# A change to a kernel

A Trainium2 kernel in raw Bass. Each change is traced through the code before it is run; then its result is given, and at the end why.

## The inputs

From the reference program:

~~~python
D_MODEL = 1024
BATCH = 1
SEQ = 1024
DEPTH = 1
DEC_BATCH = 8
DEC_SEQ = 8
PAST_LEN = 256
PAGE_SIZE = 128
CONV_WIDTH = D_MODEL // 2
SB_HEADS = 8
SB_HEAD_DIM = 64
SB_WIDTH = SB_HEADS * SB_HEAD_DIM
KSIZE = 3
D_FF = 2816
PLE_DIM = 256
Q_BLOCK = 128
EPS = 1e-6
SB_BIAS_INIT = -6.0
IN_SIZES = [CONV_WIDTH] * 3 + [SB_WIDTH] * 3 + [D_MODEL] * 2
N_IN = sum(IN_SIZES)
IN_SPLITS = np.cumsum(IN_SIZES)[:-1].tolist()
kernel_name = "gated_shortconv_stickbreaking_convffn_decode_step"
_drawn_inputs = setup_inputs
def setup_inputs(seed: int = 0) -> dict:
    key = jax.random.key(seed)
    ks = iter(jax.random.split(key, 40))
    f32 = jnp.float32
    n_pages = PAST_LEN // PAGE_SIZE
    n_used = DEC_BATCH * n_pages
    n_pool = n_used + n_used // 4
    def nrm(shape, scale=1.0):
        return jax.random.normal(next(ks), shape, f32) * scale
    def gain(shape):
        return 1.0 + 0.05 * jax.random.normal(next(ks), shape, f32)
    x_prompt = nrm((BATCH, SEQ, D_MODEL))
    x_sample = nrm((DEC_BATCH, DEC_SEQ, D_MODEL))
    cache_k = nrm((DEPTH, n_pool, PAGE_SIZE, SB_HEADS, SB_HEAD_DIM))
    cache_v = nrm((DEPTH, n_pool, PAGE_SIZE, SB_HEADS, SB_HEAD_DIM))
    state_conv = nrm((DEPTH, DEC_BATCH, KSIZE - 1, CONV_WIDTH))
    state_ffn_conv = nrm((DEPTH, DEC_BATCH, KSIZE - 1, 2 * D_FF))
    page_table = jax.random.permutation(next(ks), n_pool)[:n_used].reshape(DEC_BATCH, n_pages).astype(jnp.int32)
    p_prompt = nrm((DEPTH, BATCH, SEQ, PLE_DIM))
    p_sample = nrm((DEPTH, DEC_BATCH, DEC_SEQ, PLE_DIM))
    return {
        "x_prompt": x_prompt, "x_sample": x_sample,
        "cache_k": cache_k, "cache_v": cache_v,
        "state_conv": state_conv, "state_ffn_conv": state_ffn_conv,
        "page_table": page_table, "p_prompt": p_prompt, "p_sample": p_sample,
        "g_pre_mix": gain((DEPTH, D_MODEL)),
        "w_in": nrm((DEPTH, D_MODEL, N_IN), D_MODEL ** -0.5),
        "w_conv_a": nrm((DEPTH, KSIZE, CONV_WIDTH), KSIZE ** -0.5),
        "w_a": nrm((DEPTH, CONV_WIDTH, D_MODEL), CONV_WIDTH ** -0.5),
        "w_b": nrm((DEPTH, SB_WIDTH, D_MODEL), SB_WIDTH ** -0.5),
        "sb_bias": SB_BIAS_INIT + nrm((DEPTH, SB_HEADS), 0.1),
        "w_o": nrm((DEPTH, D_MODEL, D_MODEL), D_MODEL ** -0.5),
        "g_post_mix": gain((DEPTH, D_MODEL)),
        "g_pre_ffn": gain((DEPTH, D_MODEL)),
        "w_up": nrm((DEPTH, D_MODEL, 2 * D_FF), D_MODEL ** -0.5),
        "w_conv_f": nrm((DEPTH, KSIZE, 2 * D_FF), KSIZE ** -0.5),
        "b_conv_f": nrm((DEPTH, 2 * D_FF), 0.01),
        "w_down": nrm((DEPTH, D_FF, D_MODEL), D_FF ** -0.5),
        "g_post_ffn": gain((DEPTH, D_MODEL)),
        "w_ple": nrm((DEPTH, PLE_DIM, D_MODEL), PLE_DIM ** -0.5),
        "g_ple_gate": gain((DEPTH, D_MODEL)),
        "w_ple_gate": nrm((DEPTH, D_MODEL, D_MODEL), D_MODEL ** -0.5),
        "g_post_ple": gain((DEPTH, D_MODEL)),
    }
def setup_inputs(seed=0):
    import zlib
    import numpy as np
    out = dict(_drawn_inputs(seed))
    spreads = {}
    factors = {'sb_bias': 8.0, 'b_conv_f': 7.739, 'g_ple_gate': 5.719}
    for name, (base, spread) in spreads.items():
        noise = np.random.default_rng([zlib.crc32(name.encode()), seed]).standard_normal(out[name].shape)
        drawn = base * np.exp(spread * noise) if base else spread * noise
        out[name] = __import__('jax').numpy.asarray(drawn.astype(out[name].dtype))
    for name, factor in factors.items():
        out[name] = (out[name] * factor).astype(out[name].dtype)
    return out
~~~

## The kernel

This version passes the check below. Parts that the changes do not touch are left out, as marked.

~~~python
from contextlib import ExitStack, contextmanager
import concourse.bass as bass
from concourse import mybir
F32 = mybir.dt.float32
F32R = mybir.dt.float32r
I32 = mybir.dt.int32
ALU = mybir.AluOpType
ACT = mybir.ActivationFunctionType
ds = bass.ds
P = 128
D = 1024
KD = D // P
SEQ = 1024
NB, NT = 8, 8
NS = NB * NT
TOK = SEQ + NS
GROUPS = [(0, 384), (384, 384), (768, 320)]
NG = 3
BLK = SEQ // P
# ... lines 20 to 24 left out
PAGES = 2
# ... lines 26 to 28 left out
UW = SEQ + 2 + NB * (NT + 2)
US = SEQ + 2
GAINS = ["g_pre_mix", "g_post_mix", "g_pre_ffn", "g_post_ffn", "g_ple_gate", "g_post_ple"]
STEPS = [(h, qh, kb) for h in range(2) for qh in range(2) for kb in range(4 * qh + 3, -1, -1)]
NPS = len(STEPS)
NSTEP = NPS + 1
SAMPLE = NPS
SLOTS = NSTEP + 3
# ... lines 37 to 43 stand in the diff
def step_shape(s):
    if s == SAMPLE:
        return 0, 384, True, True, True
    h, qh, kb = STEPS[s]
    q0 = max(kb * P, qh * 512)
    return q0 - qh * 512, qh * 512 + 512 - q0, kb >= 4 * qh, kb == 4 * qh + 3, kb == 0
COMPS = [s for s in range(NSTEP) if not step_shape(s)[4]]
# ... lines 51 to 57 stand in the diff
    return ends
ENDS = job_ends()
LAST_UP = NC4 * 10 + 8 + 8 + 4 + 60 - 1
XHI1 = 2 * NC4 + KD * NG
XHI2 = XHI1 + KD * NG + NFF + 2 * NG
class Count:
    def __init__(self):
        self.base, self.turn = 0, None
    def at(self, d=0):
        v = self.base + d
        return v if self.turn is None else v + self.turn
    def step(self, k=1):
        self.base += k
        return self.at()
# ... lines 72 to 74 left out
        before = {c: c.base for c in adds}
# ... lines 76 to 82 left out
        c.base = before[c] + n * per
def build(nc, inp, out, gate_spill):
    with ExitStack() as ctx:
# ... lines 86 to 89 left out
        def at(name, shape, offset, dt=F32):
            size = 4
            for x in shape[1:]:
                size *= x
            assert BASE + offset + size <= TOP, (name, offset + size)
            return nc.alloc_sbuf_tensor_at(name, shape, dt, offset=BASE + offset)
# ... lines 96 to 98 left out
            def take(self, name, shape, dt=F32):
                size = 4
                for x in shape[1:]:
                    size *= x
                t = at(name, shape, self.p, dt)
                self.p += (size + 31) // 32 * 32
                assert self.p <= self.end, (name, self.p, self.end)
                return t
        ACTS = 8 * TOK * 4
        R1, R2, R3 = 0, 2 * ACTS, 4 * ACTS
        RTOP = TOP - BASE
# ... lines 110 to 118 left out
        ple = at("ple", [P, KD, TOK], R1 + ACTS)
# ... lines 120 to 130 left out
        rs = a.take("rs", [P, TOK])
# ... lines 132 to 143 left out
        qbd = a.take("qbd", [P, NB, 2, NT])
        R3T = a.p
        a = Region(R3T, RTOP)
        ss = a.take("ss", [P, TOK])
        sq = [a.take(f"sq{i}", [P, 384]) for i in range(2)]
        tmp = [a.take(f"tmp{i}", [P, 384]) for i in range(2)] + [at("tmp2", [P, 384], (RTOP - 384 * 4) // 32 * 32)]
        NORM = a.p
        ms, rt, t1 = (a.take(n, [P, TOK]) for n in ("ms", "rt", "t1"))
        xn2s = a.take("xn2s", [NS, D])
        trif, compf = a.take("trif", [P, P]), a.take("compf", [P, P])
        gnat = a.take("gnat", [6 * KD, P])
        brow = a.take("brow", [1, 8])
        a = Region(R2 + ACTS, R3)
        qT, kT, vT = (a.take(n, [P, TOK]) for n in ("qT", "kT", "vT"))
        pk = at("pk", [P, 2, 4, P], a.p - TOK * 4)
        vn = a.take("vn", [P, BLK + 1, P])
        pkT = a.take("pkT", [P, PAGES * NB * P])
        a2 = Region(R3T, RTOP)
        pv = a2.take("pv", [P, PAGES * NB, P])
        uc = a2.take("uc", [P, UW])
        tm1 = a.take("tm1", [P, 384])
        stg = [a2.take(f"stg{i}", [P, 384]) for i in range(NG)]
        z = [a2.take(f"z{i}", [P, 512]) for i in range(3)]
        tt = [a2.take(f"tt{i}", [P, 512]) for i in range(2)]
        lh = [a2.take(f"lh{i}", [P, 512], F32R) for i in range(2)]
        ll = [a2.take(f"ll{i}", [P, 512], F32R) for i in range(2)]
        aa = [a.take(f"aa{i}", [P, 512]) for i in range(2)]
        cwr = a.take("cwr", [2 * NB + 3, P])
# ... lines 172 to 178 stand in the diff
        mb = [a.take(f"mb{i}", [P, 384]) for i in range(3)]
        a = Region(NORM, RTOP)
        ug, uv = a.take("ug", [P, UW]), a.take("uv", [P, UW])
        cg = a.take("cg", [P, TOK])
        a = Region(a.p, RTOP)
        cv = a.take("cv", [P, TOK])
# ... lines 185 to 188 left out
        a = Region(NORM + 2 * TOK * 4, RTOP)
        pl, ph = a.take("pl", [P, 2, TOK], F32R), a.take("ph", [P, 2, TOK], F32R)
        def f(t):
            return t.bitcast(F32)
        banks = [nc.alloc_psum_tensor(f"bank{i}", [P, 512], F32) for i in range(8)]
# ... lines 194 to 207 left out
        stg_out = [sem(f"stg_out{g}") for g in range(NG)]
        vn_out = sem("vn_out")
# ... lines 210 to 221 left out
        a_m = sem("a_m")
        a_abs, a_exp, a_ln, a_lhi, a_a = (sem(n) for n in ("a_abs", "a_exp", "a_ln", "a_lhi", "a_a"))
        a_rt = sem("a_rt")
# ... lines 225 to 231 left out
        d_unit = sem("d_unit")
        d_r = sem("d_r")
        d_ms = sem("d_ms")
        d_self = sem("d_self")
# ... lines 236 to 272 left out
        kp_o, vp_o = (out[n].rearrange("l n (b p) h d -> p (l n b) (h d)", p=P) for n in ("k_prompt", "v_prompt"))
        ks_o, vs_o = (out[n].rearrange("l b t h d -> (l b t) (h d)") for n in ("k_sample", "v_sample"))
# ... lines 275 to 286 left out
        def part(t, g):
            o, w = GROUPS[g]
            return t[..., o:o + w]
# ... lines 290 to 299 left out
        def _(sp):
            def hold(sem_, value):
                sp.wait_ge(sem_, value)
                sp.sem_inc(sp_held, 1)
            job = Count()
            def load(parts):
# ... lines 306 to 308 left out
                for dst, src in parts(raw[s]):
                    sp.dma_start(dst, src).then_inc(raw_in[s], 16)
                job.step()
            def tall(w, col):
                def parts(r):
                    r = r[:, :].rearrange("p (k n) -> p k n", n=P)
                    return [(r[:, 4 * i:4 * i + 4, :], w[:, 4 * i:4 * i + 4, ds(col, P)]) for i in range(2)]
                return parts
            def wide(w, k, col):
                def parts(r):
                    r = r[:, :].rearrange("p (k n) -> p k n", n=512)
                    return [(r[:, i:i + 1, :], w[:, ds(k + i, 1), col:col + 512]) for i in range(2)]
# ... lines 321 to 324 left out
            for i, n in enumerate(GAINS):
                sp.dma_start(gnat[i * KD:(i + 1) * KD, :], inp[n].rearrange("l (k p) -> (l k) p", p=P)).then_inc(const_in, 16)
            sp.dma_start(brow[:, :], inp["sb_bias"]).then_inc(const_in, 16)
            for g in range(NG):
                bs = [b for b in group_blocks(g) if b < BLK]
                sp.dma_start(xn[:, bs[0]:bs[-1] + 1, :], xp[:, bs[0]:bs[-1] + 1, :]).then_inc(x_in[g], 16)
                if g == NG - 1:
                    sp.dma_start(xn[0:NS, BLK, :], xsm).then_inc(x_in[g], 16)
# ... lines 333 to 339 stand in the diff
            miscn.base = 2
            def rows_in(c):
                sp.dma_start(cwr[0:2 * NB, :], st_c[:, ds(c * P, P)]).then_inc(cwr_in, 16)
                sp.dma_start(cwr[2 * NB:2 * NB + 3, :], wc[:, ds(c * P, P)]).then_inc(cwr_in, 16)
            def cached(c, q, dst, src, done):
                for i in range(4):
                    e = 4 * q + i
                    pg, b = 1 - e // NB, e % NB
                    page = sp.value_load(pgt[0:1, b * PAGES + pg:b * PAGES + pg + 1], min_val=0, max_val=NPOOL - 1)
                    sp.dma_start(dst(q, i), src[ds(page, 1), :, ds(c * P, P)].rearrange("o p d -> p (o d)")).then_inc(done, 16)
# ... lines 350 to 353 left out
            def gate_out(c, n, back=0):
                half, sub = (n - 6) // 2, (n - 6) % 2
                for g in range(NG):
                    o, w = GROUPS[g]
                    hold(d_unit, unitn.at(3 * n + g + 1 - back))
                    sp.dma_start(gate_spill[ds(half * KD + sub + 2 * c, 1), :, o:o + w].rearrange("o p t -> p (o t)"),
                                 stg[g][:, 0:w]).then_inc(stg_out[g], 16)
# ... lines 361 to 413 left out
            def gates(m, s):
                for h in range(2):
                    sp.dma_start(gat[2 * s + h][:, :], gate_spill[ds(h * KD + m, 1), :, :].rearrange("o p t -> p (o t)")).then_inc(gat_in[s], 16)
# ... lines 417 to 462 left out
            sp.dma_start(pn[0:NS, BLK, :], psm).then_inc(p_in, 16)
# ... lines 464 to 477 left out
        def _(pool):
# ... lines 479 to 504 left out
            sqn = Count()
            def fold(gain):
                s = job.base % 2
                pool.wait_ge(raw_in[s], rawn[s].step(32))
                if gain is None:
                    pool.wait_ge(g_fold, job.at())
                    pool.sem_inc(g_fold, 1)
                else:
                    r = raw[s][:, :].rearrange("p (k n) -> p k n", n=P)
                    gv = gains[:, gain * KD:(gain + 1) * KD].unsqueeze(2).to_broadcast([P, KD, P])
                    g.tensor_tensor(r, r, gv, ALU.mult).then_inc(g_fold, 1)
                job.step()
            def add_square(gr):
# ... lines 518 to 521 left out
                pool.wait_ge(a_sq, sqn.step())
# ... lines 523 to 528 left out
            pool.wait_ge(a_m, 1)
# ... lines 530 to 555 left out
            order = [(gr, k) for gr in range(NG) for k in range(KD)]
# ... lines 557 to 564 left out
            pool.wait_ge(a_sq, sqn.at())
            pool.wait_ge(g_lo, KD * NG)
            g.memset(y[:, :, :], 0.0).then_inc(g_acc0, 1)
            pool.wait_ge(d_r, 2 * NG)
            clear_sums()
            fold(2)
            fold(2)
            with loop(pool, 10, {job: 6, rawn[0]: 96, rawn[1]: 96}):
                fold(2)
                fold(2)
                fold(None)
                fold(None)
                fold(2)
                fold(2)
            fold(None)
            fold(None)
# ... lines 581 to 583 left out
            fold(None)
            for m in range(KD):
                for gr in range(NG):
                    add_square(gr)
# ... lines 588 to 602 stand in the diff
                for s in range(2):
                    fold(4)
                    for gr in range(NG):
# ... lines 606 to 609 left out
            for gr, k in order:
# ... lines 611 to 613 left out
        def _(act):
            s_ = nc.scalar
            me = Count()
            job, unit, sqn, mis, rtn = Count(), Count(), Count(), Count(), Count()
# ... lines 618 to 636 left out
            def evac(ops, done=None):
                b = mb_[mis.base % 2]
                mis.step()
                if done is None:
                    act.wait_ge(p_m, pmn.step())
                else:
                    act.wait_ge(p_av, done)
                for i, (dst, src) in enumerate(ops(b)):
                    ins = s_.activation(dst, src, ACT.Copy)
                ins.then_inc(a_m, 1)
            def square(src, gr):
# ... lines 648 to 652 left out
                s_.activation(sq[k % 2][:, 0:GROUPS[gr][1]], src, ACT.Square).then_inc(a_sq, 1)
            def square_summed(src, gr, i):
# ... lines 655 to 660 left out
                s_.activation(sq[k % 2][:, 0:GROUPS[gr][1]], src, ACT.Square).then_inc(a_sq, 1)
            def rsqrt(summed=False):
                for gr in range(NG):
                    if summed:
                        act.wait_ge(d_ms, msn.step())
                    else:
                        act.wait_ge(d_unit, unit.step())
                    then(s_.activation(part(rt[:, :], gr), part(ms[:, :], gr), ACT.Ln))
                    s_.activation(part(rt[:, :], gr), part(rt[:, :], gr), ACT.Exp, scale=-0.5).then_inc(a_rt, 1)
# ... lines 670 to 672 left out
            evac(lambda b: [(gains[:, :], b[:, 0:6 * KD])])
            evac(lambda b: [(bias[:, :], b[:, 0:8])])
            whi()
            for gr in range(NG):
                for k in range(KD):
                    act.wait_ge(p_unit, unit.step())
                    b = ub[(unit.base - 1) % 3][:, 0:GROUPS[gr][1]]
# ... lines 680 to 682 left out
            stn = [Count() for _ in range(NG)]
            vno, soo, att = Count(), Count(), Count()
            def pair(c, it):
                evac(lambda b: [(cwt[:, :], b[:, 0:19])])
                whi()
                evac(lambda b: [(pkT[:, 0:512], b[:, :])])
                whi()
# ... lines 690 to 721 stand in the diff
                        w = step_shape(s)[1]
                        act.wait_ge(d_sp, att.at(s + 1))
# ... lines 724 to 736 left out
                    if n < NSTEP:
# ... lines 738 to 743 left out
                        s_.activation(t, t, ACT.Exp, scale=-1.0).then_inc(a_exp, 1)
                        act.wait_ge(a_exp, att.at(n + 1))
# ... lines 746 to 751 stand in the diff
                            def ops(b):
                                src = b[:, 0:P].rearrange("p (b h q) -> p b h q", b=NB, h=2)
                                r = []
                                for h in range(2):
                                    rows = slice(64 * h, 64 * h + 64)
                                    r.append((oT[rows, ds(c, 1), SEQ:TOK].rearrange("p o (b q) -> p (o b) q", q=NT), src[rows, :, h, :]))
                                return r
                        else:
                            h, qh, _ = STEPS[s]
                            def ops(b, h=h, qh=qh):
# ... lines 762 to 767 stand in the diff
                act.wait_ge(so_out, soo.at())
                evac(lambda b: [(sot[0:2, 0, :], b[0:2, 0:P])])
                act.wait_ge(a_m, mis.at())
                act.dma_start(cp_o[:, ds(c * P, P)], sot[0:2, 0, :]).then_inc(so_out, 16)
                evac(lambda b: [(sot[:, 1, :], b[0:2 * NB, 0:P])])
                act.wait_ge(a_m, mis.at())
                act.dma_start(cs_o[:, ds(c * P, P)], sot[:, 1, :]).then_inc(so_out, 16)
# ... lines 775 to 777 left out
            with loop(act, NC4, {fld: 3 * NIN, job: NIN, mis: M_ITER, pmn: PM_ITER, att: NSTEP, cmp: len(COMPS), stn[0]: 80, stn[1]: 80,
                                 stn[2]: 96, vno: 64, soo: 32}) as c:
# ... lines 780 to 782 left out
            act.wait_ge(d_unit, ENDS[39])
            for src, dst in ((cout, ch), (oT, oh)):
                for k in range(NC4):
                    s_.activation(dst[:, k, :], src[:, k, :], ACT.Copy).then_inc(a_xhi, 1)
# ... lines 787 to 808 left out
            def squares(m):
                for gr in range(NG):
                    act.wait_ge(d_unit, unit.step())
# ... lines 812 to 843 left out
            def states(t):
                act.wait_ge(so_out, soo.at())
                evac(lambda b: [(fsot[:, :, :], b[0:18, 0:2 * P].rearrange("r (h n) -> r h n", h=2))])
                act.wait_ge(a_m, mis.at())
                for h in range(2):
                    act.dma_start(fp_o[:, ds(t * P + h * FF, P)], fsot[0:2, h, :]).then_inc(so_out, 16)
                    act.dma_start(fs_o[:, ds(t * P + h * FF, P)], fsot[2:18, h, :]).then_inc(so_out, 16)
# ... lines 851 to 882 left out
            def squares_of(m):
                for gr in range(NG):
                    act.wait_ge(d_unit, u0 + NG * m + gr + 1)
# ... lines 886 to 891 left out
            for i in range(2 * NG):
                act.wait_ge(p_unit, unit.step())
                gr, k = i // 2, i % 2
                s_.activation(part(ph[:, k, :], gr), ub[(unit.base - 1) % 3][:, 0:GROUPS[gr][1]], ACT.Copy).then_inc(a_xhi, 1)
                xhn.step()
# ... lines 897 to 905 stand in the diff
            rsqrt(True)
            en, sg = Count(), Count()
            tables("sigmoid_and_others")
            def gate(m):
                for gr in range(NG):
                    act.wait_ge(d_unit, unit.step())
                    t = tmp[gr][:, 0:GROUPS[gr][1]]
                    s_.activation(t, t, ACT.Sigmoid).then_inc(a_sig, 1)
                    act.wait_ge(d_e, en.step())
                    square(part(y[:, ds(m, 1), :].rearrange("p o t -> p (o t)"), gr), gr)
            act.wait_ge(p_sum, smn.at())
            turn_jobs = (2, 6)
            with loop(act, 3, {fld: 6, job: 2, unit: 6, sqn: 6, gsn: 6, en: 6}) as t:
# ... lines 919 to 928 left out
            for i in range(NG * KD):
# ... lines 930 to 937 left out
                else:
                    s_.activation(o[:, 0:2, :], b[:, 0:2, :], ACT.Copy)
                    s_.activation(o[0:NS, 2, :], b[0:NS, 2, :], ACT.Copy).then_inc(a_nat, 1)
                if k == KD - 1:
                    act.wait_ge(a_nat, i + 1)
                    nb = 3 if gr < 2 else 2
                    act.dma_start(yp_o[:, 3 * gr:3 * gr + nb, :], on[:, gr % 2, 0:nb, :]).then_inc(y_out[0 if gr != 1 else 1], 16)
                    if gr == 2:
                        act.dma_start(ys_o, on[0:NS, 0, 2, :]).then_inc(y_out[0], 16)
        @block.vector
        def _(dve):
# ... lines 949 to 954 left out
            def wlo():
                s = job.base % 2
                dve.wait_ge(a_hi, job.step())
                v.tensor_tensor(wl[s][:, :], raw[s][:, :], f(wh[s][:, :]), ALU.subtract).then_inc(d_lo, 1)
            def bank(gr):
                u = unit.base
                dve.wait_ge(p_unit, unit.step())
                return ub[u % 3][:, 0:GROUPS[gr][1]]
            def mean(gr, summed=None):
                if summed is None:
                    v.tensor_scalar(part(ms[:, :], gr), bank(gr), 1.0 / D, EPS, ALU.mult, ALU.add).then_inc(d_unit, 1)
                else:
                    dve.wait_ge(p_sum, summed + KD * (gr + 1))
                    v.tensor_scalar(part(ms[:, :], gr), banks[3 + gr][:, 0:GROUPS[gr][1]], 1.0 / D, EPS, ALU.mult, ALU.add).then_inc(d_ms, 1)
                    msn.step()
            def newton(gr, summed=None):
                if summed is None:
                    dve.wait_ge(d_unit, unit.at())
                else:
                    dve.wait_ge(d_ms, msn.at())
                dve.wait_ge(a_rt, rtn.step())
                r0, t, m, r = (part(x[:, :], gr) for x in (rt, t1, ms, rs))
                then(v.tensor_tensor(t, r0, r0, ALU.mult))
                then(v.scalar_tensor_tensor(out=t, in0=t, scalar=-0.5, in1=m, op0=ALU.mult, op1=ALU.mult))
                v.scalar_tensor_tensor(out=r, in0=t, scalar=1.5, in1=r0, op0=ALU.add, op1=ALU.mult).then_inc(d_r, 1)
            def rstat(summed=None):
                for gr in range(NG):
                    mean(gr, summed)
                for gr in range(NG):
                    newton(gr, summed)
                dve.wait_ge(d_r, rtn.at())
# ... lines 986 to 989 left out
            wlo()
            for gr in range(NG):
                for k in range(KD):
                    b = bank(gr)
                    dve.wait_ge(a_sq, unit.at())
                    v.tensor_tensor(part(xl[:, k, :], gr), b, part(f(xh[:, k, :]), gr), ALU.subtract).then_inc(d_unit, 1)
            rstat()
            pm, mis, att, stn, son = Count(), Count(), Count(), [Count() for _ in range(NG)], Count()
            cmp = Count()
            def scaled(dst, b, gr):
                v.tensor_tensor(dst, b, part(rs[:, :], gr), ALU.mult).then_inc(d_unit, 1)
# ... lines 1001 to 1018 left out
            def pair(c):
# ... lines 1020 to 1028 left out
                dve.wait_ge(d_unit, unit.at())
# ... lines 1030 to 1042 left out
                dve.wait_ge(a_m, mis.at(1))
                v.tensor_copy(us[:, :, 0:2], cwt[:, 0:16].rearrange("p (b t) -> p b t", t=2))
                taps = []
                def fill(i):
                    kind, gr = i // 3, i % 3
# ... lines 1048 to 1052 left out
                    if kind == 0:
                        for j, (d, cols) in enumerate(padded(uc, gr)):
                            ins = v.tensor_tensor(d, like(b[:, cols], d), like(part(rs[:, :], gr)[:, cols], d), ALU.mult)
                        ins.then_inc(d_unit, 1)
                    elif kind == 1:
                        scaled(tm1[:, 0:w], b, gr)
                        dve.wait_ge(d_unit, unit.at())
# ... lines 1060 to 1068 left out
                    elif kind == 2:
                        scaled(tm1[:, 0:w], b, gr)
                        dve.wait_ge(d_unit, unit.at())
                        cc = part(cout[:, ds(c, 1), :].rearrange("p o t -> p (o t)"), gr)
                        then(v.tensor_tensor(cc, cc, tm1[:, 0:w], ALU.mult))
                    else:
                        dve.wait_ge(stg_out[gr], stn[gr].at((16 if gr < 2 else 32) + 16 * (kind - 3)))
                        scaled(stg[gr][:, 0:w], b, gr)
                for n in range(SLOTS):
# ... lines 1078 to 1088 left out
                    if n < NSTEP:
                        w = step_shape(n)[1]
                        dve.wait_ge(p_s, att.at(n + 1))
                        dve.wait_ge(a_a, att.at(max(0, n - 2)))
# ... lines 1093 to 1100 stand in the diff
                        dve.wait_ge(a_lhi, att.at(s + 1))
# ... lines 1102 to 1107 stand in the diff
                att.step(NSTEP)
                mis.step(M_ITER)
                pm.step(PM_ITER)
                for gr in range(NG):
                    stn[gr].step(80 if gr < 2 else 96)
            mis.base = pm.base = 2
            with loop(dve, NC4, {job: NIN, unit: 3 * NIN, mis: M_ITER, pm: PM_ITER, att: NSTEP, stn[0]: 80, stn[1]: 80,
                                 stn[2]: 96, me: PAIR_SELF}) as c:
# ... lines 1116 to 1122 left out
            def merge(m, s):
# ... lines 1124 to 1126 left out
                for gr in range(NG):
                    b = bank(gr)
                    v.tensor_tensor(ma[gr][:, 0:GROUPS[gr][1]], b, part(gat[2 * s][:, :], gr), ALU.mult).then_inc(d_unit, 1)
                dve.wait_ge(a_sig, sg.at(2))
                sg.step(2)
                for gr in range(NG):
                    w = GROUPS[gr][1]
                    b = bank(gr)
                    v.tensor_tensor(mb[gr][:, 0:w], b, part(gat[2 * s + 1][:, :], gr), ALU.mult).then_inc(d_unit, 1)
                    dve.wait_ge(d_unit, unit.at())
                    v.tensor_tensor(ma[gr][:, 0:w], ma[gr][:, 0:w], mb[gr][:, 0:w], ALU.add).then_inc(d_x, 1)
                for gr in range(NG):
# ... lines 1139 to 1141 left out
                    v.tensor_tensor(lo, ma[gr][:, 0:GROUPS[gr][1]], f(hi), ALU.subtract).then_inc(d_mrg, 1)
# ... lines 1143 to 1146 left out
            def plain(m):
                for gr in range(NG):
                    b = bank(gr)
                    v.tensor_copy(part(y[:, ds(m, 1), :].rearrange("p o t -> p (o t)"), gr), b).then_inc(d_unit, 1)
# ... lines 1151 to 1155 left out
            def normed(gain, gr, k):
                yy = part(y[:, k, :], gr)
                col = gain * KD + k
                v.scalar_tensor_tensor(out=yy, in0=yy, scalar=gains[:, col:col + 1], in1=part(rs[:, :], gr),
                                       op0=ALU.mult, op1=ALU.mult).then_inc(d_t, 1)
                tn.step()
            order = [(gr, k) for gr in range(NG) for k in range(KD)]
            def residual(gain, ready, add):
                for gr in range(NG):
                    mean(gr)
                for i in range(len(order) + 1):
                    if i < len(order):
                        gr, k = order[i]
                        if k == 0:
                            newton(gr)
                            dve.wait_ge(d_r, rtn.at())
                        normed(gain, gr, k)
# ... lines 1173 to 1184 stand in the diff
            mf.base = 2 + NC4 * M_ITER
            pmf = Count()
# ... lines 1187 to 1189 left out
            def states_in(pr, back):
                dve.wait_ge(a_m, mf.at(back))
                for h, u in enumerate((ug, uv)):
# ... lines 1193 to 1195 left out
            def into(u):
                for gr in range(NG):
                    b = bank(gr)
                    for d, cols in padded(u, gr):
                        ins = v.tensor_tensor(d, like(b[:, cols], d), like(part(rs[:, :], gr)[:, cols], d), ALU.mult)
                    ins.then_inc(d_unit, 1)
                dve.wait_ge(d_unit, unit.at())
# ... lines 1203 to 1224 left out
            def down_unit(m, gr):
                b = bank(gr)
                yy = part(y[:, m, :], gr)
                v.tensor_tensor(yy, yy, b, ALU.add).then_inc(d_unit, 1)
            def ffn(first):
# ... lines 1230 to 1257 left out
                for _ in conv_val(1):
                    pass
# ... lines 1260 to 1266 left out
            for half in range(2):
                wlo()
                for i in range(12):
                    down_unit(4 * half + i // 3, i % 3)
                    if i % 6 == 5:
                        k = KD // 2 + 2 * half + i // 6
                        v.tensor_tensor(xw[:, k, :], f(bl[:, k, :]), f(bh[:, k, :]), ALU.add)
            for i in range(6):
                gr, k = i // 2, i % 2
# ... lines 1276 to 1292 stand in the diff
            def gate(m):
                for gr in range(NG):
                    w = GROUPS[gr][1]
                    scaled(tmp[gr][:, 0:w], bank(gr), gr)
                    dve.wait_ge(a_sig, sgn.step())
                    e = part(y[:, ds(m, 1), :].rearrange("p o t -> p (o t)"), gr)
                    v.tensor_tensor(e, tmp[gr][:, 0:w], part(ple[:, ds(m, 1), :].rearrange("p o t -> p (o t)"), gr),
                                    ALU.mult).then_inc(d_e, 1)
            with loop(dve, 3, {job: 2, unit: 6, sgn: 6}) as t:
                for s in range(2):
                    wlo()
                    gate(t * 2 + s)
            wlo()
# ... lines 1306 to 1309 left out
            def low_added(i):
                dve.wait_ge(g_xl, xln.step())
# ... lines 1312 to 1318 stand in the diff
            job, unit, mis, att, cmp = Count(), Count(), Count(), Count(), Count()
            def free_bank():
                u = unit.base
                if u >= 3:
                    pe.wait_ge(d_unit, unit.at(-2))
                unit.step()
                return ub[u % 3]
            def products(gr, terms, last_of_job=False):
                b = free_bank()[:, 0:GROUPS[gr][1]]
                n = len(terms)
                for i, (h, l, xhi, xlo) in enumerate(terms):
# ... lines 1330 to 1340 left out
            def stat():
                for gr in range(NG):
                    b = free_bank()[:, 0:GROUPS[gr][1]]
                    pe.wait_ge(g_ss, ssn.base - (8 * (NG - 1 - gr) if ssg[0] else 0))
                    t_.matmul(b, ones[:, :], part(ss[:, :], gr), start=True, stop=True).then_inc(p_unit, 1)
            ssn, ssg, sqn = Count(), [True], Count()
            def summed(i):
                gr, k = i // KD, i % KD
                j = sqn.base
                pe.wait_ge(a_sq, sqn.step())
                t_.matmul(banks[3 + gr][:, 0:GROUPS[gr][1]], ones[:, :], sq[j % 2][:, 0:GROUPS[gr][1]],
                          start=(k == 0), stop=(k == KD - 1), skip_group_check=True).then_inc(p_sum, 1)
            def misc():
                pe.wait_ge(a_m, mis.at(-1))
# ... lines 1355 to 1380 left out
            def pair():
# ... lines 1382 to 1392 left out
                def new_rows(src, u, gr):
                    pe.wait_ge(d_unit, unit.at(u + gr + 1 - (unit.base - u0)))
                    b = misc()
                    for j, bl_ in enumerate(group_blocks(gr)):
                        w = block_rows(bl_)
                        ins = turned(b[0:w, j * P:(j + 1) * P], src[:, bl_ * P:bl_ * P + w])
                    ins.then_inc(p_m, 1)
# ... lines 1400 to 1406 left out
                    past(gr + 1)
                begin_job()
# ... lines 1409 to 1416 stand in the diff
                    b = sb_[s % 2]
                    pe.wait_ge(d_z, att.at(max(0, s - 1)))
# ... lines 1419 to 1425 left out
                    else:
# ... lines 1427 to 1429 left out
                        t_.matmul(b[0:NS, 0:P], kT[:, SEQ:TOK], flat, start=False, stop=True, skip_group_check=True)
                        for e in range(PAGES * NB):
                            ins = t_.matmul(b[:, P + 16 * e:P + 16 * e + 16], pkT[:, e * P:(e + 1) * P],
                                            flat[:, 16 * (e % NB):16 * (e % NB) + 16], start=False, stop=True, skip_group_check=True)
# ... lines 1434 to 1472 left out
                def piece(i, k):
                    gr, s = i % 3, (job.base - (0 if i % 3 == 0 and k == 0 else 1)) % 2
                    if k == 0:
                        if gr == 0:
                            begin_job()
                        fbank[0] = free_bank()[:, 0:GROUPS[gr][1]]
# ... lines 1479 to 1485 left out
                for n in range(SLOTS):
# ... lines 1487 to 1489 left out
                        values(n - 3)
                    for q in range(PIECES * n, PIECES * (n + 1)):
# ... lines 1492 to 1497 stand in the diff
                cmp.step(len(COMPS))
                pe.wait_ge(d_so, son.step())
                turned(misc()[0:2, 0:P], so[:, 0:2]).then_inc(p_m, 1)
                turned(misc()[0:2 * NB, 0:P], so[:, 2:18]).then_inc(p_m, 1)
            with loop(pe, NC4, {job: NIN, unit: 3 * NIN, mis: M_ITER, att: NSTEP, cmp: len(COMPS), cwn: 32,
                                pkn[0]: 128, pkn[1]: 128, pvn: 256, son: 1, qn: 1}):
                pair()
            def branches(s, first=False):
                begin_job()
                for i, (hi, lo) in enumerate(((ch, cl), (oh, ol))):
# ... lines 1508 to 1572 left out
            with loop(pe, 10, {job: 6, unit: 36, mis: 4, cwn: 192, son: 2, xlo: 2}):
# ... lines 1574 to 1577 left out
            down(1, 1)
            pe.wait_ge(p_in, 32)
            for gr in range(NG):
# ... lines 1581 to 1596 stand in the diff
                for s in range(2):
                    begin_job()
                    for gr in range(NG):
                        tile(gr, s, bh, bl)
            ssn.step(24)
            ssg[0] = False
            stat()
# ... lines 1604 to 1629 left out
def kernel(**inputs):
# ... lines 1631 to 1635 left out
    for name in _INS:
        arrays[f"in_{name}"] = np.ascontiguousarray(inputs[name])
        inp[name] = nc.dram_tensor(f"in_{name}", arrays[f"in_{name}"].shape, mybir.dt.from_np(arrays[f"in_{name}"].dtype),
                                   kind="ExternalInput").ap()
# ... lines 1640 to 1645 left out
~~~

## The check

Each version is built for the chip and then run in the instruction-level simulator with its race detector on. The run must end, and the outputs must be finite and agree with the reference within bounds. A version can fail by a data race, a semaphore race, a deadlock, NaN or inf, wrong values, a read of memory that it has not written, or a refusal by the build. The simulator fills memory that was never written with NaN and refuses most reads of bytes that still belong to an earlier tile.

## Change 1, to the kernel above

~~~diff
--- before.py
+++ after.py
@@ -37,7 +37,7 @@
 IN_FILL = 21
 PIECES = IN_FILL * KD // SLOTS
 assert PIECES * SLOTS == IN_FILL * KD
-AHEAD = 2
+AHEAD = 1
 FILL_AT = {(KD * i + KD - 1) // PIECES: i for i in range(IN_FILL)}
 M_ITER = 18
 PM_ITER = 13
@@ -51,7 +51,7 @@
 def job_ends():
     n, ends = 27, []
     for units in ([3] * 40 + [6] * 8 + [3] * 8 + [(27, 3)] + [3] * 3 + [3, 3, 12, 12, 3, 3] * 10 + [12] * 2
-                  + [(6, 12), 12] + [(3, 3)] + [3] * 7):
+                  + [(6, 12), (3, 12)] + [3] * 8):
         gap, k = units if isinstance(units, tuple) else (0, units)
         n += gap + k
         ends.append(n)
@@ -172,7 +172,7 @@
         so = a.take("so", [P, 18])
         sot = a2.take("sot", [2 * NB, 2, P])
         cwt = a2.take("cwt", [P, 19])
-        pgt = a2.take("pgt", [1, NB * PAGES], I32)
+        pgt = a.take("pgt", [1, NB * PAGES], I32)
         a = Region(R3T, RTOP)
         gat = [a.take(f"gat{i}", [P, TOK]) for i in range(4)]
         ma = [a.take(f"ma{i}", [P, 384]) for i in range(3)]
@@ -333,7 +333,6 @@
                 if g == 0:
                     load(in_job(0, 0))
                     load(in_job(0, 1))
-            hold(d_r, NG)
             sp.dma_start(pgt[:, :], inp["page_table"].rearrange("b g -> (b g)").rearrange("(o n) -> o n", o=1)).then_inc(page_in, 16)
             hold(page_in, 16)
             miscn, avn = Count(), Count()
@@ -588,15 +587,16 @@
                 if m == 3:
                     fold(None)
             fold(4)
-            fold(4)
             xln = Count()
             def add_low(gr, k):
                 pool.wait_ge(d_t, 48 + xln.step())
                 g.tensor_tensor(part(y[:, k, :], gr), part(y[:, k, :], gr), part(f(bl[:, k, :]), gr), ALU.add).then_inc(g_xl, 1)
             xhn.base = XHI2
-            for gr, k in order:
+            for i, (gr, k) in enumerate(order):
                 low(gr, k)
                 sqn.step()
+                if i == 6:
+                    fold(4)
             pool.wait_ge(d_r, 4 * NG)
             clear_sums()
             with loop(pool, 3, {job: 2, rawn[0]: 32, rawn[1]: 32, sqn: 6, gsn: 6}):
@@ -690,32 +690,33 @@
                 for q in range(1, 4):
                     evac(lambda b: [(pkT[:, q * 512:(q + 1) * 512], b[:, :])])
                 whi()
-                for kind in range(2):
-                    for g in range(NG):
-                        if kind == 0:
-                            act.wait_ge(stg_out[g], stn[g].at())
-                            dst = stg[g][:, :].rearrange("p (b n) -> p b n", n=P)
-                        else:
-                            if g == 0:
-                                act.wait_ge(vn_out, vno.at())
-                            dst = vn[:, 3 * g:3 * g + 3, :]
-                        def ops(b, dst=dst, g=g):
-                            b = b[:, 0:384].rearrange("p (b n) -> p b n", n=P)
-                            if g < 2:
-                                return [(dst, b)]
-                            return [(dst[:, 0:2, :], b[:, 0:2, :]), (dst[0:NS, 2, :], b[0:NS, 2, :])]
-                        evac(ops)
-                        act.wait_ge(a_m, mis.at())
-                        o, os_, sm = (kp_o, ks_o, stg_out[g]) if kind == 0 else (vp_o, vs_o, vn_out)
-                        nb = 3 if g < 2 else 2
-                        act.dma_start(o[:, 3 * g:3 * g + nb, ds(c * P, P)], dst[:, 0:nb, :]).then_inc(sm, 16)
-                        if g == 2:
-                            act.dma_start(os_[:, ds(c * P, P)], dst[0:NS, 2, :]).then_inc(sm, 16)
-                        if kind == 0:
-                            stn[g].step(16 if g < 2 else 32)
+                def natural(kind, g):
+                    if kind == 0:
+                        act.wait_ge(stg_out[g], stn[g].at())
+                        dst = stg[g][:, :].rearrange("p (b n) -> p b n", n=P)
+                    else:
+                        if g == 0:
+                            act.wait_ge(vn_out, vno.at())
+                        dst = vn[:, 3 * g:3 * g + 3, :]
+                    def ops(b):
+                        b = b[:, 0:384].rearrange("p (b n) -> p b n", n=P)
+                        if g < 2:
+                            return [(dst, b)]
+                        return [(dst[:, 0:2, :], b[:, 0:2, :]), (dst[0:NS, 2, :], b[0:NS, 2, :])]
+                    evac(ops)
+                    act.wait_ge(a_m, mis.at())
+                    o, os_, sm = (kp_o, ks_o, stg_out[g]) if kind == 0 else (vp_o, vs_o, vn_out)
+                    nb = 3 if g < 2 else 2
+                    act.dma_start(o[:, 3 * g:3 * g + nb, ds(c * P, P)], dst[:, 0:nb, :]).then_inc(sm, 16)
+                    if g == 2:
+                        act.dma_start(os_[:, ds(c * P, P)], dst[0:NS, 2, :]).then_inc(sm, 16)
+                    if kind == 0:
+                        stn[g].step(16 if g < 2 else 32)
+                for g in range(NG):
+                    natural(0, g)
+                natural(1, 0)
                 for g in range(NG):
                     stn[g].step(64)
-                vno.step(64)
                 for n in range(SLOTS):
                     if n >= 1 and n - 1 < NSTEP:
                         s = n - 1
@@ -746,6 +747,8 @@
                         s_.activation(t, t, ACT.Ln, bias=1.0).then_inc(a_ln, 1)
                     if FILL_AT.get(n, 1) % 3 == 0:
                         whi()
+                    if n < NG - 1:
+                        natural(1, n + 1)
                     if n >= 3 and step_shape(n - 3)[4]:
                         s = n - 3
                         if s == SAMPLE:
@@ -762,6 +765,7 @@
                                 rows = slice(64 * h, 64 * h + 64)
                                 return [(oT[rows, ds(c, 1), qh * 512:qh * 512 + 512].rearrange("p o t -> p (o t)"), b[rows, :])]
                         evac(ops, att.at(s + 1))
+                vno.step(64)
                 att.step(NSTEP)
                 cmp.step(len(COMPS))
                 fld.step(3 * NIN)
@@ -897,9 +901,10 @@
             whi()
             for m in range(KD // 2, KD):
                 squares_of(m)
-            unit.base += KD * NG
+            unit.base += KD * NG // 2
             whi()
             rsqrt()
+            unit.base += KD * NG // 2
             assert xhn.base == XHI2
             act.wait_ge(g_x, KD // 2)
             update(d_x, dxn)
@@ -1093,8 +1098,6 @@
                         off = bias2[:, STEPS[n][0]:STEPS[n][0] + 1] if n < SAMPLE else 0.0
                         v.tensor_scalar(z[n % 3][:, 0:w], sb_[n % 2][:, 0:w], SCALE, off, ALU.mult, ALU.add).then_inc(d_z, 1)
                     i = FILL_AT.get(n)
-                    if i is not None and i % 3 == 0:
-                        wlo()
                     if n >= 1 and n - 1 < NSTEP:
                         s = n - 1
                         w = step_shape(s)[1]
@@ -1102,6 +1105,8 @@
                         v.tensor_tensor(ll[s % 2][:, 0:w], tt[s % 2][:, 0:w], f(lh[s % 2][:, 0:w]), ALU.subtract).then_inc(d_llo, 1)
                     if i is not None:
                         fill(i)
+                        if i % 3 == 0:
+                            wlo()
                     for op in taps:
                         next(op, None)
                         next(op, None)
@@ -1173,12 +1178,14 @@
                     if i:
                         ready(i)
                         add(*order[i - 1])
+                    yield
             def last_normed(i):
                 dve.wait_ge(d_t, tn.at(0 if i == len(order) else -1))
             def add_turned(gr, k):
                 yy = part(y[:, k, :], gr)
                 v.tensor_tensor(yy, yy, bank(gr), ALU.add).then_inc(d_unit, 1)
-            residual(1, last_normed, add_turned)
+            for _ in residual(1, last_normed, add_turned):
+                pass
             rstat(0)
             xhn.base += KD * NG
             mf = Count()
@@ -1276,17 +1283,20 @@
                 b = bank(gr)
                 dve.wait_ge(a_xhi, xhn.step())
                 v.tensor_tensor(part(pl[:, k, :], gr), b, part(f(ph[:, k, :]), gr), ALU.subtract).then_inc(d_unit, 1)
-            for m in range(KD):
-                if m % 4 == 0:
-                    wlo()
-                for gr in range(NG):
-                    b = bank(gr)
-                    v.tensor_copy(part(ple[:, m, :], gr), b).then_inc(d_unit, 1)
             def add_whole(gr, k):
                 yy = part(y[:, k, :], gr)
                 v.tensor_tensor(yy, yy, part(xw[:, k, :], gr), ALU.add).then_inc(d_x, 1)
             dve.wait_ge(g_x, KD // 2)
-            residual(3, last_normed, add_whole)
+            res = residual(3, last_normed, add_whole)
+            for m in range(KD):
+                if m % 4 == 0:
+                    wlo()
+                for gr in range(NG):
+                    if m >= KD // 2:
+                        next(res)
+                    v.tensor_copy(part(ple[:, m, :], gr), bank(gr)).then_inc(d_unit, 1)
+            for _ in res:
+                pass
             rstat(24)
             en, sgn = Count(), Count()
             sgn.base = 16
@@ -1312,7 +1322,8 @@
             def add_high(gr, k):
                 yy = part(y[:, k, :], gr)
                 v.tensor_tensor(yy, yy, part(f(bh[:, k, :]), gr), ALU.add).then_inc(d_x, 1)
-            residual(5, low_added, add_high)
+            for _ in residual(5, low_added, add_high):
+                pass
         @block.tensor
         def _(pe):
             t_ = nc.tensor
@@ -1409,8 +1420,7 @@
                 for gr in range(NG):
                     tile(gr, (job.base - 1) % 2, xh, xl)
                     new_rows(kT, 3, gr)
-                for gr in range(NG):
-                    new_rows(vT, 6, gr)
+                new_rows(vT, 6, 0)
                 obank = {}
                 def scores(s):
                     o, w, dg, first, last = step_shape(s)
@@ -1492,6 +1502,8 @@
                         if q == PIECES * n + AHEAD and 0 <= n - 2 < NSTEP:
                             within(n - 2)
                         piece(*divmod(q, KD))
+                    if n < NG - 1:
+                        new_rows(vT, 6, n + 1)
                     if n - 2 in COMPS:
                         rest(n - 2)
                 att.step(NSTEP)
@@ -1581,16 +1593,19 @@
                 for k in range(2):
                     x_turned(gr, k, pn, pn[0:NS, BLK, :])
             pe.wait_ge(d_unit, unit.at())
+            ssn.step(24)
+            sqn.base += KD * NG
             for half in range(2):
                 begin_job()
+                if half:
+                    stat()
                 for m in range(4):
                     for gr in range(NG):
                         products(gr, [(wh[half][:, k * 512 + m * P:k * 512 + (m + 1) * P], wl[half][:, k * 512 + m * P:k * 512 + (m + 1) * P],
                                        part(ph[:, k, :], gr), part(pl[:, k, :], gr)) for k in range(2)])
-            ssn.step(24)
-            stat()
-            sqn.base += KD * NG
-            for i in range(NG * KD):
+                        if half and NG * m + gr >= 2:
+                            summed(NG * m + gr - 2)
+            for i in range(NG * KD // 2 - 2, NG * KD):
                 summed(i)
             pe.wait_ge(g_lo, 2 * KD * NG)
             with loop(pe, 4, {job: 2, unit: 6}):
~~~

### Trace

1. Hunks in order.
- `AHEAD` 2 to 1: slot position of `within(n - 2)` on PE.
- `job_ends`: `[(6, 12), 12] + [(3, 3)] + [3] * 7` becomes `(6, 12), (3, 12)` then `[3] * 8`; touches `ENDS`.
- `pgt` moves from `a2` (R3T upward) to `a` (R2 + ACTS).
- SP: `hold(d_r, NG)` before the `pgt` load goes.
- Pool: the second `fold(4)` moves to after `i == 6` of the `low` loop.
- ACT pair: `natural(kind, g)`; V groups 1 and 2 go into slots 0 and 1; `vno.step(64)` moves behind the slots.
- ACT ple phase: `unit.base` advance split around `rsqrt()`.
- DVE pair: `wlo()` goes after `fill(i)`.
- DVE: `residual` becomes a generator; two calls are drained; `residual(3, ...)` is interleaved with the `ple` copies for m >= 4.
- PE pair: `new_rows(vT, 6, g)` for g = 1, 2 goes into slots 0 and 1.
- PE ple phase: `stat()` runs after the second `begin_job()`, and `summed` is interleaved with the second half's products.

2. Slots and `AHEAD`. STEPS has 2 x (4 + 8) = 24 entries, so NSTEP = 25, SLOTS = 28, PIECES = 168 / 28 = 6. With AHEAD = 1 the test hits once per slot, at q = 6n + 1. No count changes.

3. `ENDS`. Old: gap 6, 12, 12, gap 3, then eight jobs of 3. New: gap 6, 12, gap 3, 12, eight of 3. PE issues six turned units, 12 units, `begin_job()`, three `stat` units, 12 units. The table matches, and the total is equal.

4. `pgt` space. Region `a` from R2 + ACTS: three of 4352 = 13056, `vn` 4608, `pkT` 8192, `tm1` 1536, `aa` 4096, `cwr` 512, `so` 72 rounded to 96: 32096 bytes. `pgt` adds 64, giving 32160, under ACTS = 34816. Could the early load strike a live buffer? The old place shared bytes with `ss`/`ms`/`gnat`, which explains the removed hold. What holds R2 + ACTS during the input phase is partly left out (lines 120 to 130), so that is not settled; no printed line puts anything at the new offset then.

5. V rows. PE slot n does `new_rows(vT, 6, n + 1)` for n = 0, 1, and ACT slot n does `natural(1, n + 1)`. The misc sequence stays K0, K1, K2, V0, V1, V2 on both sides. ACT's first attention evacuation is for s = 3 (h 0, qh 0, kb 0) at n = 6, so it does not get between them. `values(n - 3)` first runs at n = 3, after both. `vno.at()` is read only for g == 0, so the later step keeps its value, and `vno` still gains 64 per trip. The wait inside `values` that guards `vn` is left out.

6. DVE `wlo` after `fill`. Fill 0 ends at q = 7, slot 1; `wlo` then prepares the next job, whose `begin_job` is q = 24, slot 4. `fill(0)` waits only for PE unit work of slots up to 1. No loop of waits forms, and each job still gets one `wlo`.

7. ple phase, unit order. PE: stat x 3, then units c = 0..11 of half 1. DVE at m = 4, gr = 0: `wlo()`, then `next(res)` runs `mean(0..2)` (three `bank` calls), `newton(0)`, `normed`, yields, then copies c = 0. The bank order agrees. ACT: base + 12, three `rsqrt` waits, + 12; this agrees too.

8. Deadlock question in that phase. After unit c PE does `summed(c - 2)`, which needs `a_sq` for element c - 2, which needs the add made in DVE call c - 1; that call needs only copies up to c - 2, whose units are already issued. ACT's square j reusing `sq[j % 2]` needs `summed(j - 2)`, after unit j, which needs copy j - 3. Progress holds. DVE's `wlo()` at m = 4 wants gate job 0: Pool's first `fold(4)` follows the squares, and ACT runs `whi()` before `rsqrt()`, so neither waits for this residual. Pool's `fold(4)` at i == 6 serves gate job 1, needed only later. `dve.wait_ge(g_x, KD // 2)` now precedes the copies; the Pool lines from the first `fold(None)` after the gap through the squares show no `g_x` work, so those increments come before the fold of the first ple job, which DVE has already relied on.

9. What does the earlier `newton` write? `newton` writes `rt`-derived values: `then(v.tensor_tensor(t, r0, r0, ALU.mult))` with `t = part(t1[:, :], gr)`. Placement: `NORM = a.p`, then `ms, rt, t1 = (a.take(n, [P, TOK]) ...)`. TOK * 4 = 4352, a multiple of 32, so `ms` is at NORM + 0, `rt` at NORM + 4352, `t1` at NORM + 8704 to 13056. The operands of the ple products: `a = Region(NORM + 2 * TOK * 4, RTOP)`, `pl = a.take("pl", [P, 2, TOK], F32R)`. That is NORM + 8704, so `pl[:, 0, :]` occupies exactly the bytes of `t1`, column for column. `ms` and `rt` lie clear below.

10. Is the overlap ordered? Before the change, `stat()` came after all 24 ple units and DVE copied all of them before `mean` and `newton`, so every read of `pl` had finished. Now DVE calls `next(res)` before copying unit c = 0. PE's unit c = 0 (gr = 0) passes `part(ph[:, k, :], gr), part(pl[:, k, :], gr)` for k = 0, 1. It waits in `free_bank` on `unit.at(-2)`, the `d_unit` of stat group 0, which `mean(0)` gives. `newton(0)` waits for DVE's own `d_unit` and for `a_rt`, which depends on the `mean` results. It waits for no `p_unit` beyond the stats. So the PE read of `pl[:, 0, 0:384]` and DVE's writes of `t1[:, 0:384]` are unordered, on engines that the Trainium skill's architecture overview calls parallel and synchronised only through semaphores.

11. Could a left-out line rebind `t1`? Lines 185 to 188 are hidden, but the printed `newton` names `t1`, and the only printed allocation is the one above. A rebinding would be a guess.

12. Consequence beyond the race: `t1` ends as -0.5 * r * r * ms, near -0.5. Units m = 5 to 7 of group 0 read that instead of the low part of the p input; `newton(1)` at call 8 does the same to group 1. On a chip, values for `ple` would be far off, though finite.

13. Other new overlaps. `summed` writes `banks[3 + gr]` while ple products use `ub`; `summed(0)` waits for `a_sq`, issued by ACT after its state evacuations. `sqn.base` and `ssn` are advanced before their uses, so the thresholds are right.

14. Ranking: the `t1`/`pl[:, 0, :]` conflict arises on every schedule, because no wait joins the two accesses, and the race detector should meet it before outputs are compared. On a chip, the wrong values are its follow-on. The hidden tenancy of `pgt`'s new bytes is only a possibility. The forecast is a data race in SBUF in the second ple half.

Verdict before the run: it fails with a data race (chance of passing: 4 in 100).

### Result

The version failed with a data race.

~~~text
RaceCondition: Single-core race (core 0)
WRITE(t1_96) without proper synchronization with prior op READ(pl_149) which is PE instruction #10087, but this WRITE is only synchronized with PE instructions through #10085.
Prior Instruction I-9683 :  PE Matmult out=[dt.float32@bank0_set:[[512, 128], [1, 384]]] in=[dt.float32r@pl_149_set:[[2176, 128], [1, 384]], dt.float32r@wh1_71_set:[[1024, 128], [1, 128]]] start_tensor_calc=False stop_tensor_calc=False tile_size=(128, 128) tile_position=(0, 0) 
Current Instruction I-5929 : DVE TensorTensor wait:S[a_rt]>=10 out=[dt.float32@t1_96_set:[[1088, 128], [1, 384]]] in=[dt.float32@rt_95_set:[[1088, 128], [1, 384]], dt.float32@rt_95_set:[[1088, 128], [1, 384]]] op=AluOpType.mult  update:S[d_self]++1
~~~

## Trying a fix

Steps 9 and 10 found this fault. The message's WRITE is `newton(0)`'s first product into `t1`, behind `a_rt` >= 10. Its READ is PE #10087, a ple Matmult on `pl` and `wh1`, while DVE's synchronisation reaches only #10085. The scratch must leave `pl`'s bytes.

~~~diff
--- before.py
+++ after.py
@@ -979,5 +979,5 @@
                     dve.wait_ge(d_ms, msn.at())
                 dve.wait_ge(a_rt, rtn.step())
-                r0, t, m, r = (part(x[:, :], gr) for x in (rt, t1, ms, rs))
+                r0, t, m, r = (part(x[:, :], gr) for x in (rt, rs, ms, rs))
                 then(v.tensor_tensor(t, r0, r0, ALU.mult))
                 then(v.scalar_tensor_tensor(out=t, in0=t, scalar=-0.5, in1=m, op0=ALU.mult, op1=ALU.mult))
~~~

The scratch now lies in the group's own `rs` columns, which the last product overwrites anyway after the same cross-engine waits. Both `then` calls order the in-place steps, `rt` and `ms` stay intact, and the arithmetic is unchanged. No count or space total moves, and the interleaving stays. The remaining risk is a second fault in unprinted tenancies, such as those of `xw` or `bh`, reached only after this point. A pass is likely. Chance of passing: 84 in 100.

The patched version passed the check.

The run confirms that no race and no wrong value is left in the simulator, and shows no second fault behind the first; the patched version was not run on a chip. The patch cures the fault: `newton` no longer writes `pl`'s bytes, no wait is added, and nothing of the change is given up. `t1` keeps its allocation but has no printed user left. The `pgt` move and the dropped hold ran only together with the rest.

## Why change 1 failed

The rule is the message's: a write must be ordered behind earlier reads of the same bytes. In the starting kernel all 24 `ple` copies preceded `residual(3, ...)`, so every matmul reading `pl` had finished before `newton` wrote its scratch. A chip would be harmed too (not run): its engines run in parallel with semaphores alone ordering them, and the group-0 units for m = 5 to 7, gated by a copy after `newton(0)`, would read overwritten bytes.

The trace in hindsight. Steps 9 and 10 decided it, finding the shared bytes and the missing wait. Step 4 is false in "The old place shared bytes with `ss`/`ms`/`gnat`, which explains the removed hold": the printed takes put old `pgt` at R3T + 36800, while that scratch ends with `brow` at R3T + 29216. Its 32160-byte sum is right. The `g_x` argument of step 8 and the `vn` guard of step 5 rest on left-out lines, as does the early tenancy of the new `pgt` bytes. The patched version keeps the reordering and the `pgt` move and passes, which settles those for the simulator only. Step 12 is right for group 0, but "does the same to group 1" holds only for m = 7. The copies of m = 4 to 6 of group 1 precede `newton(1)`, so those units had finished their reads. Unit m = 7 comes on PE after `summed(7)`, which by step 8 needs the add made in DVE call 8, behind `newton(1)`, so it reads the overwritten bytes. The wrong values were not run on their own.

To carry over. When a phase is interleaved with an earlier one, list every scratch buffer its helpers write, here `t1` inside `newton`, and compare its byte offset with operands the other engine still reads.
